# A change to a kernel

A Trainium2 kernel in raw Bass. Each change is traced through the code before it is run; then its result is given, and at the end why.

## The inputs

From the reference program:

~~~python
D_MODEL = 1024
BATCH = 1
SEQ = 256
DEPTH = 2
N_A_LAYERS = DEPTH // 2
N_B_LAYERS = DEPTH - N_A_LAYERS
N_DENSE_LAYERS = (DEPTH + 1) // 2
N_MOE_LAYERS = DEPTH // 2
HGRN_EXPAND = 128
HGRN_HEADS = D_MODEL // HGRN_EXPAND
HGRN_DK = HGRN_EXPAND
HGRN_DV = D_MODEL // HGRN_HEADS
HGRN_CHUNK = 64
SWA_HEAD_DIM = 64
SWA_Q_HEADS = D_MODEL // SWA_HEAD_DIM
SWA_KV_HEADS = 4
SWA_GROUP = SWA_Q_HEADS // SWA_KV_HEADS
WINDOW = 128
REL_BUCKETS = 32
REL_MAX_DIST = 128
D_FF_DENSE = 2816
N_EXPERTS = 8
TOP_K = 2
D_FF_EXPERT = 3584
MOE_BLOCK = 256
NORM_EPS = 1e-6
kernel_name = 'hybrid_hgrn2_swa_yoco_moe'
_drawn_inputs = setup_inputs
def setup_inputs(seed: int = 0) -> dict:
    key = jax.random.key(seed)
    ks = jax.random.split(key, 24)
    D = D_MODEL
    f32 = jnp.float32
    def w(k, shape, fan_in):
        return jax.random.normal(k, shape, f32) * (fan_in ** -0.5)
    def gain(k, shape):
        return 1.0 + 0.05 * jax.random.normal(k, shape, f32)
    q_width = SWA_Q_HEADS * SWA_HEAD_DIM
    kv_width = 2 * SWA_KV_HEADS * SWA_HEAD_DIM
    return {
        'x': jax.random.normal(ks[0], (BATCH, SEQ, D), f32),
        'hgrn_w_in': w(ks[1], (N_A_LAYERS, D, 4 * D), D),
        'hgrn_lb': 0.1 * jax.random.normal(ks[2], (DEPTH + 1, D), f32),
        'hgrn_gnorm': gain(ks[3], (N_A_LAYERS, HGRN_DV)),
        'hgrn_w_out': w(ks[4], (N_A_LAYERS, D, D), D),
        'swa_w_q': w(ks[5], (N_B_LAYERS, D, q_width), D),
        'swa_q_gain': gain(ks[6], (N_B_LAYERS, SWA_HEAD_DIM)),
        'swa_sink': jax.random.normal(ks[7], (N_B_LAYERS, SWA_Q_HEADS), f32),
        'swa_w_o': w(ks[8], (N_B_LAYERS, q_width, D), q_width),
        'kv_norm': gain(ks[9], (D,)),
        'kv_w': w(ks[10], (D, kv_width), D),
        'k_gain': gain(ks[11], (SWA_HEAD_DIM,)),
        'rel_bias': 0.5 * jax.random.normal(ks[12], (REL_BUCKETS, SWA_Q_HEADS), f32),
        'attn_norm': gain(ks[13], (DEPTH, D)),
        'ffn_norm': gain(ks[14], (DEPTH, D)),
        'ffn_w_gate': w(ks[15], (N_DENSE_LAYERS, D, D_FF_DENSE), D),
        'ffn_w_up': w(ks[16], (N_DENSE_LAYERS, D, D_FF_DENSE), D),
        'ffn_w_down': w(ks[17], (N_DENSE_LAYERS, D_FF_DENSE, D), D_FF_DENSE),
        'moe_router': w(ks[18], (N_MOE_LAYERS, D, N_EXPERTS), D),
        'moe_w_gate': w(ks[19], (N_MOE_LAYERS, N_EXPERTS, D, D_FF_EXPERT), D),
        'moe_w_up': w(ks[20], (N_MOE_LAYERS, N_EXPERTS, D, D_FF_EXPERT), D),
        'moe_w_down': w(ks[21], (N_MOE_LAYERS, N_EXPERTS, D_FF_EXPERT, D), D_FF_EXPERT),
    }
def setup_inputs(seed=0):
    import zlib
    import numpy as np
    out = dict(_drawn_inputs(seed))
    spreads = {}
    factors = {}
    for name, (base, spread) in spreads.items():
        noise = np.random.default_rng([zlib.crc32(name.encode()), seed]).standard_normal(out[name].shape)
        drawn = base * np.exp(spread * noise) if base else spread * noise
        out[name] = jnp.asarray(drawn.astype(out[name].dtype))
    for name, factor in factors.items():
        out[name] = (out[name] * factor).astype(out[name].dtype)
    return out
~~~

## The kernel

This version passes the check below. Parts that the changes do not touch are left out, as marked.

~~~python
import math
from contextlib import ExitStack
import numpy as np
import concourse.bass as bass
from concourse import mybir
P = 128
D = 1024
KT = D // P
T = 256
TT = T // P
HEADS, HD = 8, 128
CH = 64
NCH = T // CH
QH, KVH, AD = 16, 4, 64
# ... lines 15 to 17 left out
FF = 2816
E, FE = 8, 3584
FKT = FE // P
EPS = 1e-6
MASKED = -1e30
CW = 2048
RAW, SPLIT = 6, 3
LEAD = 2
N_IN, N_OUT, N_FF, N_DOWN, N_K, N_Q, N_V, N_O = 16, 4, 2 * FF // 256, FF // 256, 1, 4, 1, 4
C_OUT = N_IN
C_FF = C_OUT + N_OUT
C_DOWN = C_FF + N_FF
C_KV = C_DOWN + N_DOWN
C_Q = C_KV + N_K
C_V = C_Q + N_Q
C_O = C_V + N_V
C_MOE = C_O + N_O
CAP, GRPS, GTOK = 96, 3, 32
# ... lines 36 to 41 left out
K_ID, K_ANTI, K_TRI, K_STRICT, K_IOTA, K_HOT, K_MASK, K_END = 0, 128, 256, 640, 768, 896, 1280, 1664
# ... lines 43 to 66 left out
def build_program(nc, a, out):
# ... lines 68 to 70 left out
    MUL, ADD, SUB = ALU.mult, ALU.add, ALU.subtract
# ... lines 72 to 77 left out
    for part in (1, 0, 2, 3):
# ... lines 79 to 84 left out
    for half in range(2):
# ... lines 86 to 90 left out
        sup, half, kt = i // (2 * KT), i // KT % 2, i % KT
# ... lines 92 to 97 left out
    scratch = nc.dram_tensor("bias_rows", [QH, 3 * P], f32, kind="Internal").ap()
    slot_rows = nc.dram_tensor("slot_rows", [ROWS, D], f32, kind="Internal").ap()
    x_rows = slot_rows.rearrange("r (q d) -> (r q) d", q=4)
    ctx = ExitStack()
    with ctx:
        def sb(stack, name, shape, dt=f32):
            return stack.enter_context(nc.sbuf_tensor(name, shape, dt))
        def sem(name):
            return ctx.enter_context(nc.semaphore(name))
# ... lines 107 to 110 left out
        ht_hi = sb(ctx, "ht_hi", [P, KT, T], f32r)
        ht_lo = sb(ctx, "ht_lo", [P, KT, T], f32r)
        xs = sb(ctx, "xs", [P, TT, D])
        const = sb(ctx, "const", [P, K_END])
        vecs = sb(ctx, "vecs", [64, P])
        cols = sb(ctx, "cols", [P, 64])
        gain_row = sb(ctx, "gain_row", [P, D])
# ... lines 118 to 122 left out
        router = sb(ctx, "router", [P, KT, E])
        bias_row = sb(ctx, "bias_row", [QH, 3 * P])
        tok_sum = sb(ctx, "tok_sum", [P, 4, TT])
        tok_rstd = sb(ctx, "tok_rstd", [P, 4, TT])
# ... lines 127 to 129 left out
        minus_half = sb(ctx, "minus_half", [P, TT])
# ... lines 131 to 133 left out
        items = sb(ctx, "items", [1, 32], i32)
# ... lines 135 to 140 left out
        w_hi = sb(dense, "w_hi", [P, SPLIT, CW], f32r)
        w_lo = sb(dense, "w_lo", [P, SPLIT, CW], f32r)
# ... lines 143 to 182 left out
        sinkd = sb(s, "sinkd", [P, KVH, TT, GRP])
        rsum = sb(s, "rsum", [P, KVH, TT, GRP])
        s.close()
        dense.close()
        up_more = sb(ctx, "up_more", [P, UP_RING - RAW, CW])
# ... lines 188 to 194 stand in the diff
        quarters = sb(ctx, "quarters", [P, 4])
        passed = sb(ctx, "passed", [P, TT, 2, 44])
        block_of = sb(ctx, "block_of", [P, TT, 2])
        yb = sb(ctx, "yb", [CAP, D])
        pos = sb(ctx, "pos", [P, TT, 2])
        gate = sb(ctx, "gate", [P, TT, 2])
        end_sel = sb(ctx, "end_sel", [P, TT, 2, CAP])
        end_selT = sb(ctx, "end_selT", [CAP, T])
        s = ExitStack()
        e_silu = sb(s, "e_silu", [P, GRPS, 512])
        e_hid = sb(s, "e_hid", [P, GRPS, 512])
# ... lines 206 to 213 stand in the diff
        hot = sb(ctx, "hot", [P, TT, 2, E])
        mask = sb(ctx, "mask", [P, TT, E])
        rank = sb(ctx, "rank", [P, TT, E])
        big = sb(ctx, "big", [P, TT, E])
        more = sb(ctx, "more", [P, 2, E])
        over = sb(ctx, "over", [P, E + 1])
        which = sb(ctx, "which", [P, E + 1])
        ones = sb(ctx, "ones", [P, E + 1])
        base = sb(ctx, "base", [P, E])
# ... lines 223 to 226 left out
        itf = sb(ctx, "itf", [1, 32])
        banks = [ctx.enter_context(nc.psum_tensor(f"bank{i}", [P, 512], f32)) for i in range(8)]
# ... lines 229 to 231 left out
        split_ready = sem("split_ready")
        chunk_used = sem("chunk_used")
        tile_done = sem("tile_done")
        params_loaded = sem("params_loaded")
        router_loaded = sem("router_loaded")
        consts_loaded = sem("consts_loaded")
        x_loaded = [sem(f"x_loaded{t}") for t in range(TT)]
        stats_ready = sem("stats_ready")
        act_own = sem("act_own")
        dve_own = sem("dve_own")
# ... lines 242 to 244 left out
        turn_free = sem("turn_free")
        eps_ready = sem("eps_ready")
        rstd_ready = sem("rstd_ready")
# ... lines 248 to 254 left out
        h_part = sem("h_part")
        part_done = sem("part_done")
# ... lines 257 to 288 left out
        hid_ready = sem("hid_ready")
        mid_rounded = sem("mid_rounded")
        mid_split = sem("mid_split")
        kv_out = sem("kv_out")
        logits_full = sem("logits_full")
# ... lines 294 to 303 stand in the diff
        routed = sem("routed")
        first_sel = sem("first_sel")
        up_full = [sem(f"up_full{i}") for i in range(UP_RING)]
        dn_full = [sem(f"dn_full{i}") for i in range(DN_RING)]
        up_used = sem("up_used")
        dn_used = sem("dn_used")
        gathered = sem("gathered")
        x_ready = sem("x_ready")
# ... lines 312 to 334 left out
        def split_view(buf, c, width):
            return buf[:, c % SPLIT, :].rearrange("p (k c) -> p k c", c=width)
        def up_slot(i):
            k = i % UP_RING
            return raw[:, (C_MOE + k) % RAW, :] if k < RAW else up_more[:, k - RAW, :]
        LOGIT_BANKS = ([banks[2], banks[3], banks[0]], [banks[4], banks[5], banks[1]])
        OUT_BANKS = [[banks[2], banks[3]], [banks[0], banks[4]]]
        TURN_ATT = 2 + HEADS + 4 + TT + 4 + 4 * KVH
        GROUPS = ((0, 0), (0, 1), (1, 0), (1, 1))
        FRESH_1 = [banks[4], banks[5], banks[2], banks[3]]
# ... lines 345 to 351 stand in the diff
                sp.dma_start(h[:, t, :], a["x"][0][P * t:P * t + P, :]).then_inc(x_loaded[t], 16)
            loads = [
                (const[:, K_HOT:K_END], a["shape_constants"][:, K_HOT:K_END]),
                (rel[:, :], a["rel_bias"]),
                (gain_row[:, :], a["ffn_norm"][1:2, :].to_broadcast([P, D])),
                (gnorm[:, :], a["hgrn_gnorm"][0:1, :].to_broadcast([P, HD])),
                (qgain[:, :], a["swa_q_gain"][0:1, :].to_broadcast([P, AD])),
                (kgain[:, :], a["k_gain"].unsqueeze(0).to_broadcast([P, AD])),
                (sink[:, :], a["swa_sink"][0:1, :].to_broadcast([P, QH])),
            ]
            for c, src in enumerate(stream):
                if c == 4:
# ... lines 364 to 374 stand in the diff
                if c == 0:
                    sp.dma_start(dst[:, 0:4, :], src[:, 0:4, :]).then_inc(first_full, 16)
                    sp.dma_start(dst[:, 4:8, :], src[:, 4:8, :]).then_inc(raw_full[0], 16)
                else:
                    sp.dma_start(dst, src).then_inc(raw_full[c % RAW], 16)
            def load_up(e, i, used):
                if used is not None:
                    sp.wait_ge(up_used, used)
                    sp.sem_inc(sp_pace, 1)
                src = up_source(e, i)
                sp.dma_start(up_slot(i)[:, 0:src.shape[1]], src).then_inc(up_full[i % UP_RING], 16)
            def load_down(e, i, used):
                if used is not None:
                    sp.wait_ge(dn_used, used)
                    sp.sem_inc(sp_pace, 1)
                dst = dn[:, i % DN_RING, :].rearrange("p (k c) -> p k c", k=2)
                sp.dma_start(dst, down_source(e, i)).then_inc(dn_full[i % DN_RING], 16)
            for i in range(RAW):
                sp.wait_ge(split_ready, C_MOE - RAW + i + 1)
                load_up(0, i, None)
            sp.wait_ge(chunk_used, C_MOE)
            sp.wait_ge(h_part, 3 * 4)
# ... lines 397 to 421 left out
            for t in range(TT):
                for half in range(2):
                    cut = slice(512 * half, 512 * half + 512)
                    sp.wait_ge(combined, 2 * t + half + 1)
                    sp.dma_start(out[0][P * t:P * t + P, cut], h[:, t, cut]).then_inc(stored, 16)
            sp.wait_ge(stored, 16 * TT * 2)
        @block.gpsimd
        def _(pool):
            own = [0]
            def then(ins):
                own[0] += 1
                ins.then_inc(pool_own, 1)
                pool.wait_ge(pool_own, own[0])
            def inverse_root(i):
                pool.wait_ge(stats_ready, TT * i)
                mine = tok_rstd[:, i - 1, :]
                then(nc.gpsimd.tensor_scalar(mine, tok_sum[:, i - 1, :], 1.0 / D, EPS, MUL, ADD))
                nc.gpsimd.tensor_tensor(mine, mine, minus_half[:, :], ALU.pow).then_inc(rstd_ready, 1)
            then(nc.gpsimd.memset(minus_half[:, :], -0.5))
            inverse_root(1)
            keep = xs[:, :, :].rearrange("p t d -> p (t d)")
            then(nc.gpsimd.memset(keep, 1.0))
            nc.gpsimd.memset(keep.rearrange("p (c s) -> p c s", s=CH)[:, :, 0:1], 0.0).then_inc(keep_ready, 1)
            pool.wait_ge(proj_free, N_IN - 8)
            for t in range(TT):
                g = og[:, t, :].rearrange("p (h e) -> p h e", e=HD)
                nc.gpsimd.tensor_tensor(g, g, gnorm[:, :].unsqueeze(1).to_broadcast([P, HEADS, HD]), MUL).then_inc(og_ready, 1)
# ... lines 449 to 455 stand in the diff
            pool.wait_ge(rows_zeroed, 16)
            for t in range(TT):
                for i in range(2):
                    for c in range(4):
# ... lines 460 to 462 left out
                        nc.gpsimd.indirect_dma_start(out=x_rows, out_offset=to, in_=xs[:, t, 256 * c:256 * c + 256],
                                                     in_offset=None).then_inc(spread[t][i], 16)
            pool.wait_ge(routed, 1)
# ... lines 466 to 473 left out
            for i in range(2):
                for t in range(TT):
                    pool.wait_ge(fetched[t][i], 16)
                    rows = early[:, t, i, :]
# ... lines 478 to 482 left out
        def _(act):
            own = [0]
            nxt = [0]
            ta = [0]
            def then(ins):
                own[0] += 1
                ins.then_inc(act_own, 1)
                act.wait_ge(act_own, own[0])
            def round_chunk(c, slot_raw, raw_count, slot):
                act.wait_ge(raw_full[slot_raw], raw_count)
                if not (isinstance(c, int) and c < SPLIT):
                    act.wait_ge(chunk_used, c - (SPLIT - 1))
                nc.scalar.activation(w_hi[:, slot, :], raw[:, slot_raw, :], ACT.Copy).then_inc(hi_ready, 1)
# ... lines 496 to 500 left out
            def head_roots(at, n, width, count):
                act.wait_ge(ssq_ready, count)
                nc.scalar.activation(rstd[:, at:at + n], ssq[:, at:at + n], ACT.Sqrt, bias=eps[:, :], scale=1.0 / width).then_inc(root_ready, 1)
            def norm_stats(i, tiles=range(TT)):
# ... lines 505 to 511 stand in the diff
                for k in range(4):
                    kt = 4 * half + k
                    ins = nc.scalar.activation(hi[:, kt, P * t:P * t + P], FRESH_2[group][:, P * k:P * k + P], ACT.Copy,
                                               scale=cols[:, gain_at + kt:gain_at + kt + 1])
                ins.then_inc(fresh_hi, 1)
            def turn_split(hi):
                for u in range(4):
                    act.wait_ge(turned, ta[0] + 1)
                    bank = turn[ta[0] % 2]
                    nc.scalar.activation(hi[:, 2 * u:2 * u + 2, :], bank[:, :].rearrange("p (k t) -> p k t", k=2),
                                         ACT.Copy).then_inc(turn_hi, 1)
                    ta[0] += 1
            act.dma_start(const[:, 0:P], a["shape_constants"][:, 0:P]).then_inc(ident_loaded, 16)
# ... lines 525 to 529 left out
            act.dma_start(const[:, P:K_HOT], a["shape_constants"][:, P:K_HOT]).then_inc(consts_loaded, 16)
# ... lines 531 to 534 left out
            def round_x(pairs):
                for u in pairs:
                    act.wait_ge(fresh_turned, u + 1)
                    for k in range(2):
                        kt = 2 * u + k
                        ins = nc.scalar.activation(ht_hi[:, kt, :], FRESH_1[u][:, T * k:T * k + T], ACT.Copy,
                                                   scale=cols[:, kt:kt + 1])
# ... lines 542 to 558 left out
            for c in range(N_IN):
# ... lines 560 to 571 left out
                part, i = divmod(c, 4)
                if part == 0:
                    act.wait_ge(feat_free, c + 1)
                    rows = fT[:, 2 * i:2 * i + 2, :].rearrange("p h t -> p (h t)")
# ... lines 576 to 629 left out
            rows = bass.AP(tensor=scratch.tensor, offset=first.offset, ap=[[1, P], [3 * P, QH], [1, 2 * P]])
# ... lines 631 to 634 left out
            for t in range(TT):
                mine = tok_rstd[:, 2, t:t + 1]
# ... lines 637 to 657 left out
            def att_round(g):
                use = ta[0] + 4 * g + 3
                act.wait_ge(turned, use + 1)
                nc.scalar.activation(ht_hi[:, 2 * g:2 * g + 2, :],
                                     turn[use % 2][:, :].rearrange("p (k t) -> p k t", k=2), ACT.Copy).then_inc(turn_hi, 1)
            for g in range(KVH):
# ... lines 664 to 668 left out
                for hh in range(GRP):
                    nc.scalar.activation(pr[:, hh, :], l[0][:, P * hh:P * hh + P], ACT.Exp, bias=negm[:, g, 0, hh:hh + 1],
                                         accum_out=rsum[:, g, 0, hh:hh + 1])
# ... lines 672 to 676 left out
                if g == 0:
                    act.wait_ge(chunk_used, C_V + 1)
                    for t in range(TT):
                        nc.scalar.activation(vt[:, t, :], banks[1][:, 256 * t:256 * t + 256], ACT.Copy,
                                             scale=tok_rstd[:, 2, t:t + 1]).then_inc(kv_out, 1)
            att_round(KVH - 2)
            round_to(C_O + 3)
            att_round(KVH - 1)
# ... lines 685 to 692 stand in the diff
            assert ta[0] == TURN0 and nxt[0] == C_MOE
            act.wait_ge(routed, 1)
            n_items = act.value_load(items[0:1, 16:17], min_val=E, max_val=MAX_ITEMS)
            with act.Fori(0, n_items) as n:
                for sup, (_, w) in enumerate(SUPERS):
                    act.wait_ge(up_used, n * N_UP + (2 * sup + 1) * KT)
                    if sup:
                        act.wait_ge(e_hid_ready, n * (2 * GRPS) + GRPS)
# ... lines 701 to 705 left out
                nc.scalar.activation(yb[GTOK:2 * GTOK, 768:1024], banks[6][CAP:P, 256:512], ACT.Copy).then_inc(yb_ready, 1)
                act.wait_ge(yb_ready, n * 2 + 3)
                act.sem_inc(act_pace, 1)
                act.dma_start(slot_rows[bass.ds(n * CAP, CAP), :], yb[:, :]).then_inc(y_stored, 16)
# ... lines 710 to 712 left out
        def _(dve):
# ... lines 714 to 716 left out
            def then(ins):
                own[0] += 1
                ins.then_inc(dve_own, 1)
                dve.wait_ge(dve_own, own[0])
# ... lines 721 to 728 left out
            def fresh_rest(hi, lo, gain_at, lo_at, group):
                t, half = group
                dve.wait_ge(fresh_hi, lo_at + 2 * t + half + 1)
                for k in range(4):
                    kt = 4 * half + k
# ... lines 734 to 748 left out
            def turn_copy(dst, part=None):
                dve.wait_ge(turned, td[0] + 1)
                src = turn[td[0] % 2][:, :] if part is None else turn[td[0] % 2][:, 0:part]
                if len(dst.shape) == 3:
                    src = src.rearrange("p (a b) -> p a b", a=dst.shape[1])
                nc.vector.tensor_copy(dst, src).then_inc(turn_free, 1)
                td[0] += 1
            def add_part(c, done, group, bank, scale):
                t, half = group
                if group == (1, 1):
                    dve.wait_ge(chunk_used, c + 1)
                else:
                    dve.wait_ge(part_done, done + 2 * t + half + 1)
                part = h[:, t, 512 * half:512 * half + 512]
                if scale is None:
                    nc.vector.tensor_tensor(part, part, bank[:, :], ADD).then_inc(h_part, 1)
                else:
                    nc.vector.scalar_tensor_tensor(out=part, in0=bank[:, :], scalar=scale, in1=part, op0=MUL, op1=ADD).then_inc(h_part, 1)
# ... lines 767 to 888 left out
            for i in range(2):
                dve.wait_ge(root_ready, i + 1)
                part = rstd[:, 4 * TT * i:4 * TT * i + 4 * TT]
# ... lines 892 to 908 left out
            add = lambda t, half: add_part(C_FF - 1, 0, (t, half), banks[2 * t + half], None)
            rest = lambda t, half: fresh_rest(ht_hi, ht_lo, 16, LO_FFN, (t, half))
            add(0, 0)
            add(0, 1)
            add(1, 0)
            rest(0, 0)
            add(1, 1)
            rest(0, 1)
            rest(1, 0)
            rest(1, 1)
            rest_to(C_FF + 1)
# ... lines 920 to 925 stand in the diff
                else:
                    dve.wait_ge(hid_ready, b)
                dve.wait_ge(chunk_used, g + 1)
                nc.vector.tensor_tensor(ff_silu[:, b % 2, :].rearrange("p (k t) -> p k t", k=2),
                                        banks[2 * (b % 2)][:, :].rearrange("p (k t) -> p k t", k=2),
                                        rstd_row[:, :].unsqueeze(1).to_broadcast([P, 2, T]), MUL).then_inc(gate_scaled, 1)
                rest_to(g + 1 + LEAD)
                if b >= 1:
                    dve.wait_ge(mid_rounded, b)
                    nc.vector.tensor_tensor(mid_lo[:, 2 * b - 2:2 * b, :], ff_hid[:, (b - 1) % 2, :].rearrange("p (k t) -> p k t", k=2),
                                            plain(mid_hi[:, 2 * b - 2:2 * b, :]), SUB).then_inc(mid_split, 1)
                dve.wait_ge(silu_ready, b + 1)
                dve.wait_ge(chunk_used, g + 2)
# ... lines 939 to 942 left out
            nc.vector.tensor_tensor(mid_lo[:, 2 * b - 2:2 * b, :], ff_hid[:, (b - 1) % 2, :].rearrange("p (k t) -> p k t", k=2),
                                    plain(mid_hi[:, 2 * b - 2:2 * b, :]), SUB).then_inc(mid_split, 1)
            rest_to(C_KV)
            down_to = [[banks[4], banks[5]], [banks[2], banks[3]]]
            add = lambda t, half: add_part(C_KV - 1, 3, (t, half), down_to[t][half], tok_rstd[:, 1, t:t + 1])
# ... lines 948 to 976 left out
            def query_norms(half):
# ... lines 978 to 980 left out
                for t in range(TT):
                    at = QH * half + 8 * t
                    part = rstd[:, at:at + 8]
# ... lines 984 to 989 left out
            for t in range(TT):
                dve.wait_ge(turned, td[0] + 1)
                for i in range(2):
                    rows = slice(AD * i, AD * i + AD)
# ... lines 994 to 1022 left out
            def att_rest(g):
                dve.wait_ge(turn_hi, rounded[0] + 1)
                nc.vector.tensor_tensor(ht_lo[:, 2 * g:2 * g + 2, :], turn[td[0] % 2][:, :].rearrange("p (k t) -> p k t", k=2),
                                        plain(ht_hi[:, 2 * g:2 * g + 2, :]), SUB).then_inc(turn_free, 1)
# ... lines 1027 to 1034 left out
            for g in range(KVH):
                if g == KVH - 1:
                    rest_to(C_O + 2)
                for u in range(3):
                    turn_copy(pTs[g % 2][:, 4 * u:4 * u + 4, :])
                if g + 1 < KVH:
                    normalise(g + 1)
                if g + 2 < KVH:
                    largest(g + 2)
                if g == KVH - 1:
# ... lines 1045 to 1064 stand in the diff
            nc.vector.tensor_scalar(base[:, :], iota8, float(CAP), None, MUL)
# ... lines 1066 to 1108 stand in the diff
            then(nc.vector.tensor_tensor(whose[:, :, :], more[0:1, :, :], row8.unsqueeze(1).to_broadcast([1, 2, E]), MUL))
            then(nc.vector.tensor_tensor(it[:, :, :, :], along(nth[:, :, :]),
# ... lines 1111 to 1124 stand in the diff
            then(nc.vector.tensor_reduce(block_of[:, :, :].rearrange("p t i -> p (t i)"), passed[:, :, :, :].rearrange("p t i s -> p (t i) s"), AX.X, ADD))
            then(nc.vector.scalar_tensor_tensor(out=block_of[:, :, :], in0=block_of[:, :, :], scalar=float(CAP), in1=pos[:, :, :], op0=MUL, op1=ADD))
            nc.vector.tensor_tensor(slot[:, :, :, :].rearrange("p t i c -> p (t i) c"), every_choice(block_of[:, :, :]).to_broadcast([P, 2 * TT, 4]),
                                    quarters[:, :].unsqueeze(1).to_broadcast([P, 2 * TT, 4]), ADD).then_inc(slots_ready, 1)
            then(nc.vector.tensor_scalar(end_base[:, :], which[:, E:E + 1], float(CAP), float(CAP * (E - 1)), MUL, ADD))
            then(nc.vector.tensor_scalar(end_pos[:, :, :], pos[:, :, :], end_base[:, :], None, SUB))
            nc.vector.tensor_scalar(in_end[:, :, :], end_pos[:, :, :], 0.0, None, ALU.is_ge)
            then(nc.vector.tensor_scalar(away[:, :, :], pos[:, :, :], -1.0, float(ZERO_ROW), MUL, ADD))
# ... lines 1133 to 1135 left out
            dve.wait_ge(routed, 1)
# ... lines 1137 to 1143 left out
            with dve.Fori(0, n_items) as n:
                for sup, (_, w) in enumerate(SUPERS):
                    dve.wait_ge(up_used, n * N_UP + (2 * sup + 2) * KT)
# ... lines 1147 to 1163 left out
            for t in range(TT):
                for half in range(2):
                    part = h[:, t, 512 * half:512 * half + 512]
# ... lines 1167 to 1169 left out
        def _(pe):
            tp = [0]
            ident = const[:, K_ID:K_ID + P]
            def product(dst, st, mv, first, last):
                nc.tensor.matmul(dst, st[0], mv[0], start=first, stop=False)
                nc.tensor.matmul(dst, st[0], mv[1], start=False, stop=False)
                return nc.tensor.matmul(dst, st[1], mv[0], start=False, stop=last)
# ... lines 1177 to 1182 left out
            def turn_rows(rows, quarters=range(4)):
                for u in quarters:
                    bank = turn_bank()
                    for k in range(2):
                        for t in range(TT):
                            kt = 2 * u + k
                            ins = nc.tensor.transpose(bank[:, 256 * k + P * t:256 * k + P * t + P],
                                                      rows(t)[:, P * kt:P * kt + P], ident)
                    ins.then_inc(turned, 1)
            def turn_fresh(t, half, at):
                pe.wait_ge(h_part, at + 2 * t + half + 1)
                bank = FRESH_2[(t, half)]
                for k in range(4):
                    kt = 4 * half + k
# ... lines 1197 to 1396 left out
            def attend(g, turned_by):
# ... lines 1398 to 1400 left out
                for hh in range(GRP):
                    row, at = AD * (hh % 2), 256 * (hh // 2)
# ... lines 1403 to 1413 left out
            attended = []
            def project_out(i):
                pe.wait_ge(turn_free, attended[i])
                to_rows(C_O + i, D, 2, 2 * i, KT, ht_hi, ht_lo, lambda t, q: OUT_BANKS[t][q][:, :], None, "parts")
            for g in range(KVH):
# ... lines 1419 to 1421 left out
                if g == KVH - 1:
                    project_out(1)
                attend(g, turned_by)
                attended.append(tp[0])
                if g == KVH - 2:
# ... lines 1427 to 1466 stand in the diff
                for j in range(GRPS):
                    for c in range(4):
                        ins = nc.tensor.matmul(out_banks[j][GTOK * c:GTOK * c + GTOK, 0:w], xT[:, j, kt, :],
                                               chunk[:, c], start=kt == 0, stop=kt == KT - 1)
                ins.then_inc(up_used, 1)
            def down_products(i):
                for half in range(2):
                    q = 2 * i + half
                    sup, m = (0, q) if q < 16 else (1, q - 16)
                    for j in range(GRPS):
                        for c in range(4):
                            d, g = (j, c) if c < GRPS else (GRPS, j)
                            ins = nc.tensor.matmul(banks[6 + j // 2][GTOK * c:GTOK * c + GTOK, 256 * (j % 2):256 * (j % 2) + 256],
                                                   hidT[sup][:, g, m, :],
                                                   dn[:, i % DN_RING, D * half + 256 * d:D * half + 256 * d + 256],
# ... lines 1482 to 1493 stand in the diff
                for i in range(N_UP):
                    sup, phase, kt = i // (2 * KT), i // KT, i % KT
                    w = SUPERS[sup][1]
                    if phase == 2 and kt == 0:
                        pe.wait_ge(e_silu_ready, n * (2 * GRPS) + GRPS)
                    if phase == 3 and kt == 0:
                        pe.wait_ge(e_hid_ready, n * (2 * GRPS) + GRPS)
                    pe.wait_ge(up_full[i % UP_RING], n * (16 * N_UP // UP_RING) + 16 * (i // UP_RING + 1))
                    up_products(banks[0:GRPS] if phase % 2 == 0 else banks[GRPS:2 * GRPS], i, w)
                for i in range(N_DN):
                    if i == 0:
                        pe.wait_ge(yb_ready, n * 2 + 1)
                        pe.wait_ge(hidT_ready, n * (2 * GRPS) + GRPS)
                    if i == 8:
                        pe.wait_ge(hidT_ready, n * (2 * GRPS) + 2 * GRPS)
# ... lines 1509 to 1534 left out
~~~

## The check

Each version is built for the chip and then run in the instruction-level simulator with its race detector on. The run must end, and the outputs must be finite and agree with the reference within bounds. A version can fail by a data race, a semaphore race, a deadlock, NaN or inf, wrong values, a read of memory that it has not written, or a refusal by the build. The simulator fills memory that was never written with NaN and refuses most reads of bytes that still belong to an earlier tile.

## Change 1, to the kernel above

~~~diff
--- before.py
+++ after.py
@@ -188,7 +188,6 @@
         dn = sb(ctx, "dn", [P, DN_RING, CW])
         xT = sb(ctx, "xT", [P, GRPS, KT, GTOK])
         sel = sb(ctx, "sel", [P, TT, CAP])
-        sel1 = sb(ctx, "sel1", [P, TT, 2, CAP])
         xr = sb(ctx, "xr", [P, GRPS, D // 4])
         slot = sb(ctx, "slot", [P, TT, 2, 4], u32)
         steps = sb(ctx, "steps", [P, 44])
@@ -206,8 +205,7 @@
         hidT = [sb(s, f"hidT{i}", [P, GRPS, n // GTOK, GTOK]) for i, (at, n) in enumerate(SUPERS)]
         s.close()
         hnT = sb(ctx, "hnT", [P, KT, T])
-        lg = sb(ctx, "lg", [P, TT, E])
-        lgT = sb(ctx, "lgT", [E, T])
+        rank0 = sb(ctx, "rank0", [P, TT, E])
         top = sb(ctx, "top", [P, TT, 8])
         topi = sb(ctx, "topi", [P, TT, 8], u32)
         topf = sb(ctx, "topf", [P, TT, 2])
@@ -294,10 +292,15 @@
         negm_ready = sem("negm_ready")
         exps_ready = sem("exps_ready")
         probs_ready = sem("probs_ready")
-        hn_ready = sem("hn_ready")
+        hn_ready = [sem(f"hn_ready{t}") for t in range(TT)]
+        router_scaled = sem("router_scaled")
+        raw_turned = sem("raw_turned")
+        rows_turned_act = sem("rows_turned_act")
+        rows_turned_dve = sem("rows_turned_dve")
         logit_full = sem("logit_full")
-        lgT_ready = sem("lgT_ready")
         mask_ready = sem("mask_ready")
+        counted = sem("counted")
+        gained = sem("gained")
         rank_full = sem("rank_full")
         gap_ready = sem("gap_ready")
         gap_exp = sem("gap_exp")
@@ -345,7 +348,17 @@
         FRESH_2 = {(0, 0): banks[6], (0, 1): banks[7], (1, 0): banks[4], (1, 1): banks[5]}
         LO_FFN, LO_KV, LO_Q = 4, 8, 12
         END_BANKS = [banks[1], banks[2], banks[5], banks[0]]
-        TURN0 = TURN_ATT + 4
+        TURN0 = TURN_ATT
+        H_MOE = 8
+        RAW_TURN = {(0, 0): banks[1], (0, 1): banks[5], (1, 0): banks[6], (1, 1): banks[7]}
+        LOGITS = [banks[2][:, 0:E], banks[1][:, 0:E]]
+        RANKS = [banks[0][:, E * t:E * t + E] for t in range(TT)]
+        COUNTS = banks[2][:, 2 * E:3 * E]
+        def normal_rows(t, c):
+            quarter = lambda row: row.rearrange("p (m c i) -> p m c i", c=4, i=GTOK)[:, :, c, :]
+            return nc.vector.scalar_tensor_tensor(out=xs[:, t, 256 * c:256 * c + 256].rearrange("p (m i) -> p m i", i=GTOK),
+                                               in0=quarter(h[:, t, :]), scalar=tok_rstd[:, 3, t:t + 1],
+                                               in1=quarter(gain_row[:, :]), op0=MUL, op1=MUL)
         @block.sync
         def _(sp):
             for t in range(TT):
@@ -364,11 +377,7 @@
                     for param, values in loads:
                         sp.dma_start(param, values).then_inc(params_loaded, 16)
                 if c == C_FF + 4:
-                    rows = a["moe_router"][0].rearrange("(q m c i) e -> q m i c e", m=4, c=4, i=GTOK)
-                    for m in range(4):
-                        part = router[GTOK * m:GTOK * m + GTOK, :, :].rearrange("p (c q) e -> p q c e", c=4)
-                        for q in range(2):
-                            sp.dma_start(part[:, q], rows[q, m]).then_inc(router_loaded, 16)
+                    sp.dma_start(router[:, :, :], a["moe_router"][0].rearrange("(k p) e -> p k e", p=P)).then_inc(router_loaded, 16)
                 if c >= RAW:
                     sp.wait_ge(split_ready, c - RAW + 1)
                 dst = raw[:, c % RAW, :].rearrange("p (k c) -> p k c", k=src.shape[1])
@@ -449,7 +458,18 @@
             inverse_root(2)
             inverse_root(3)
             nc.gpsimd.memset(kT[:, :, :, :].rearrange("p i g t -> p (i g t)"), 0.0).then_inc(keys_zeroed, 1)
-            inverse_root(4)
+            for t in range(TT):
+                if t == 1:
+                    for half in range(2):
+                        pool.wait_ge(h_part, H_MOE + 2 + half + 1)
+                        cut = slice(512 * half, 512 * half + 512)
+                        by_block = lambda row: row.rearrange("p (m c i) -> p m c i", c=4, i=GTOK)
+                        nc.gpsimd.tensor_tensor(xs[:, 1, :].rearrange("p (c m i) -> p m c i", c=4, i=GTOK)[:, 4 * half:4 * half + 4],
+                                                by_block(h[:, 1, cut]), by_block(gain_row[:, cut]), MUL).then_inc(gained, 1)
+                pool.wait_ge(stats_ready, TT * 3 + t + 1)
+                mine = tok_rstd[:, 3, t:t + 1]
+                then(nc.gpsimd.tensor_scalar(mine, tok_sum[:, 3, t:t + 1], 1.0 / D, EPS, MUL, ADD))
+                nc.gpsimd.tensor_tensor(mine, mine, minus_half[:, 0:1], ALU.pow).then_inc(rstd_ready, 1)
             pool.wait_ge(chunk_used, C_MOE)
             nc.gpsimd.memset(yb[:, :], 0.0).then_inc(yb_ready, 1)
             pool.wait_ge(slots_ready, 1)
@@ -505,7 +525,8 @@
                 for t in tiles:
                     if i:
                         act.wait_ge(h_part, 4 * (i - 1) + 2 * t + 2)
-                    nc.scalar.activation(xs[:, t, :], h[:, t, :], ACT.Square, accum_out=tok_sum[:, i, t:t + 1]).then_inc(stats_ready, 1)
+                    spare = hidT[0][:, 0:2, :, :].rearrange("p g m t -> p (g m t)") if i == 3 else xs[:, t, :]
+                    nc.scalar.activation(spare, h[:, t, :], ACT.Square, accum_out=tok_sum[:, i, t:t + 1]).then_inc(stats_ready, 1)
             def fresh_round(hi, gain_at, turned_at, group):
                 t, half = group
                 act.wait_ge(fresh_turned, turned_at + 2 * t + half + 1)
@@ -685,8 +706,19 @@
             ta[0] += 4 * KVH
             assert ta[0] == TURN_ATT
             round_to(C_MOE - 1)
-            norm_stats(3)
-            ta[0] += 4
+            def rows_copy(group):
+                t, half = group
+                act.wait_ge(raw_turned, 2 * t + half + 1)
+                nc.scalar.activation(hnT[:, 4 * half:4 * half + 4, P * t:P * t + P],
+                                     RAW_TURN[group][:, :].rearrange("p (k t) -> p k t", k=4), ACT.Copy).then_inc(rows_turned_act, 1)
+            norm_stats(3, [0])
+            rows_copy((0, 0))
+            rows_copy((0, 1))
+            rows_copy((1, 0))
+            norm_stats(3, [1])
+            act.wait_ge(gained, 2)
+            act.wait_ge(rstd_ready, 3 + TT)
+            nc.scalar.activation(xs[:, 1, :], xs[:, 1, :], ACT.Copy, scale=tok_rstd[:, 3, 1:2]).then_inc(hn_ready[1], 1)
             act.wait_ge(gap_ready, 1)
             nc.scalar.activation(gate[:, :, 1:2], gate[:, :, 1:2], ACT.Exp).then_inc(gap_exp, 1)
             nc.scalar.activation(warm[:, :], eps[:, :], ACT.Silu)
@@ -920,6 +952,10 @@
             for b in range(FF // 256):
                 g = C_FF + 2 * b
                 rest_to(g + LEAD)
+                if b == 4:
+                    dve.wait_ge(router_loaded, 16)
+                    nc.vector.tensor_tensor(router[:, :, :], router[:, :, :], cols[:, 24:32].unsqueeze(2).to_broadcast([P, KT, E]),
+                                            MUL).then_inc(router_scaled, 1)
                 if b == 0:
                     copy_row(1)
                     dve.wait_ge(row_ready, 2)
@@ -1045,20 +1081,9 @@
                     rest_to(C_O + 3)
                 att_rest(g)
             rest_to(C_MOE - 1)
-            for t in range(TT):
-                for half in range(2):
-                    add_part(C_MOE - 1, 6, (t, half), OUT_BANKS[t][half], None)
-            dve.wait_ge(rstd_ready, 4)
-            for c in range(4):
-                quarter = lambda row: row.rearrange("p (m c i) -> p m c i", c=4, i=GTOK)[:, :, c, :]
-                for t in range(TT):
-                    ins = nc.vector.scalar_tensor_tensor(out=xs[:, t, 256 * c:256 * c + 256].rearrange("p (m i) -> p m i", i=GTOK),
-                                                         in0=quarter(h[:, t, :]), scalar=tok_rstd[:, 3, t:t + 1],
-                                                         in1=quarter(gain_row[:, :]), op0=MUL, op1=MUL)
-                if c % 2:
-                    ins.then_inc(hn_ready, 1)
-            for u in range(4):
-                turn_copy(hnT[:, 2 * u:2 * u + 2, :])
+            add = lambda t, half: add_part(C_MOE - 1, 6, (t, half), OUT_BANKS[t][half], None)
+            add(0, 0)
+            add(0, 1)
             iota8 = const[:, K_IOTA:K_IOTA + E]
             nc.vector.memset(ones[:, :], 1.0)
             nc.vector.memset(over[:, :], 0.0)
@@ -1066,43 +1091,57 @@
             nc.vector.tensor_scalar(steps[:, :], const[:, K_IOTA:K_IOTA + 44], float(GTOK), float(GTOK), MUL, ADD)
             nc.vector.tensor_scalar(quarters[:, :], const[:, K_IOTA:K_IOTA + 4], float(GTOK), None, MUL)
             then(nc.vector.tensor_scalar(late[:, :], iota8, -1.0, float(E - 1), MUL, ADD))
-            dve.wait_ge(logit_full, 1)
-            nc.vector.tensor_copy(lgT[:, :], banks[0][0:E, 0:T]).then_inc(lgT_ready, 1)
-            dve.wait_ge(logit_full, 2)
-            then(nc.vector.tensor_copy(lg[:, :, :], banks[3][:, 0:TT * E].rearrange("p (t e) -> p t e", e=E)))
-            for t in range(TT):
-                ins = nc.vector.max(out=top[:, t, :], in_=lg[:, t, :])
+            add(1, 0)
+            dve.wait_ge(rstd_ready, 4)
+            for c in range(4):
+                ins = normal_rows(0, c)
+            ins.then_inc(hn_ready[0], 1)
+            add(1, 1)
+            dve.wait_ge(raw_turned, 4)
+            nc.vector.tensor_copy(hnT[:, 4:8, P:T], RAW_TURN[1, 1][:, :].rearrange("p (k t) -> p k t", k=4)).then_inc(rows_turned_dve, 1)
+            def choose(t):
+                dve.wait_ge(logit_full, t + 1)
+                then(nc.vector.max(out=top[:, t, :], in_=LOGITS[t]))
+                then(nc.vector.max_index(out=topi[:, t, :], in_max=top[:, t, :], in_values=LOGITS[t]))
+                then(nc.vector.tensor_copy(topf[:, t, :], topi[:, t, 0:2]))
+                then(nc.vector.tensor_tensor(hot[:, t, :, :], iota8.unsqueeze(1).to_broadcast([P, 2, E]),
+                                             topf[:, t, :].unsqueeze(2).to_broadcast([P, 2, E]), ALU.is_equal))
+                nc.vector.tensor_tensor(mask[:, t, :], hot[:, t, 0, :], hot[:, t, 1, :], ADD).then_inc(mask_ready, 1)
+            def first_rows(t):
+                dve.wait_ge(mask_ready, t + 1)
+                dve.wait_ge(rank_full, t + 1)
+                then(nc.vector.tensor_copy(rank0[:, t, :], RANKS[t]))
+                nc.vector.tensor_scalar(sel[:, t, :], const[:, K_IOTA:K_IOTA + CAP], rank0[:, t, 0:1], mask[:, t, 0:1],
+                                        ALU.is_equal, MUL).then_inc(first_sel, 1)
+            choose(0)
+            first_rows(0)
+            choose(1)
+            first_rows(1)
+            dve.wait_ge(rank_full, 3)
+            for i in range(2):
+                ins = nc.vector.tensor_scalar(more[:, i, :], COUNTS, float(CAP * (i + 1)), None, ALU.is_gt)
             then(ins)
-            for t in range(TT):
-                ins = nc.vector.max_index(out=topi[:, t, :], in_max=top[:, t, :], in_values=lg[:, t, :])
-            then(ins)
-            then(nc.vector.tensor_copy(topf[:, :, :], topi[:, :, 0:2]))
-            every_choice = lambda ap: ap.rearrange("p t i -> p (t i)").unsqueeze(2)
-            then(nc.vector.tensor_tensor(hot[:, :, :, :].rearrange("p t i e -> p (t i) e"), iota8.unsqueeze(1).to_broadcast([P, 2 * TT, E]),
-                                         every_choice(topf[:, :, :]).to_broadcast([P, 2 * TT, E]), ALU.is_equal))
-            nc.vector.tensor_tensor(mask[:, :, :], hot[:, :, 0, :], hot[:, :, 1, :], ADD).then_inc(mask_ready, 1)
-            nc.vector.tensor_tensor(gate[:, :, 1:2], top[:, :, 1:2], top[:, :, 0:1], SUB).then_inc(gap_ready, 1)
-            dve.wait_ge(rank_full, 1)
-            ranks = banks[1][:, 0:TT * E].rearrange("p (t e) -> p t e", e=E)
-            for i in range(2):
-                ins = nc.vector.tensor_scalar(more[:, i, :], banks[1][:, TT * E:TT * E + E], float(CAP * (i + 1)), None, ALU.is_gt)
-            nc.vector.tensor_scalar(big[:, :, :], ranks, float(CAP), float(CAP), ALU.is_ge, MUL)
-            then(nc.vector.tensor_tensor(rank[:, :, :], ranks, base[:, :].unsqueeze(1).to_broadcast([P, TT, E]), ADD))
             then(nc.vector.tensor_tensor(over[:, 1:E + 1], more[:, 0, :], more[:, 1, :], ADD))
             then(nc.vector.tensor_tensor_scan(which[:, :], ones[:, :], over[:, :], 0.0, MUL, ADD))
+            nc.vector.tensor_scalar(itf[0:1, 16:17], which[0:1, E:E + 1], float(E), None, ADD)
+            then(nc.vector.tensor_scalar(itf[0:1, 17:18], which[0:1, E:E + 1], float(E - 1), None, ADD))
+            nc.vector.tensor_copy(items[0:1, 16:18], itf[0:1, 16:18]).then_inc(counted, 1)
+            for j in range(GRPS):
+                dve.wait_ge(gathered, j + 1)
+                nc.vector.transpose(xT[:, j, :, :].rearrange("p k t -> p (k t)"), banks[GRPS + j][:, 0:256]).then_inc(x_ready, 1)
+            every_choice = lambda ap: ap.rearrange("p t i -> p (t i)").unsqueeze(2)
+            nc.vector.tensor_scalar(big[:, :, :], rank0[:, :, :], float(CAP), float(CAP), ALU.is_ge, MUL)
+            then(nc.vector.tensor_tensor(rank[:, :, :], rank0[:, :, :], base[:, :].unsqueeze(1).to_broadcast([P, TT, E]), ADD))
+            dve.wait_ge(rstd_ready, 3 + TT)
+            then(nc.vector.tensor_tensor(gate[:, :, 0:1], top[:, :, 1:2], top[:, :, 0:1], SUB))
+            nc.vector.tensor_tensor(gate[:, :, 1:2], gate[:, :, 0:1], tok_rstd[:, 3, :].unsqueeze(2), MUL).then_inc(gap_ready, 1)
             then(nc.vector.tensor_tensor(late[:, :], late[:, :], which[:, 0:E], ADD))
             then(nc.vector.tensor_tensor(big[:, :, :], big[:, :, :], late[:, :].unsqueeze(1).to_broadcast([P, TT, E]), MUL))
             then(nc.vector.tensor_tensor(rank[:, :, :], rank[:, :, :], big[:, :, :], ADD))
             then(nc.vector.tensor_tensor(hot[:, :, :, :], hot[:, :, :, :], rank[:, :, :].unsqueeze(2).to_broadcast([P, TT, 2, E]), MUL))
             then(nc.vector.tensor_reduce(pos[:, :, :].rearrange("p t i -> p (t i)"), hot[:, :, :, :].rearrange("p t i e -> p (t i) e"), AX.X, ADD))
-            then(nc.vector.tensor_tensor(sel1[:, :, :, :].rearrange("p t i c -> p (t i) c"),
-                                         const[:, K_IOTA:K_IOTA + CAP].unsqueeze(1).to_broadcast([P, 2 * TT, CAP]),
-                                         every_choice(pos[:, :, :]).to_broadcast([P, 2 * TT, CAP]), ALU.is_equal))
-            nc.vector.tensor_tensor(sel[:, :, :], sel1[:, :, 0, :], sel1[:, :, 1, :], ADD).then_inc(first_sel, 1)
             row8 = const[0:1, K_IOTA:K_IOTA + 8]
             along = lambda v: v.unsqueeze(1).to_broadcast([1, 8, 2, E])
-            nc.vector.tensor_scalar(itf[0:1, 16:17], which[0:1, E:E + 1], float(E), None, ADD)
-            nc.vector.tensor_scalar(itf[0:1, 17:18], which[0:1, E:E + 1], float(E - 1), None, ADD)
             nc.vector.tensor_copy(itf[0:1, 0:8], row8)
             nc.vector.tensor_scalar(nth[:, 0, :], which[0:1, 0:E], 0.0, None, ADD)
             nc.vector.tensor_scalar(nth[:, 1, :], which[0:1, 0:E], 1.0, None, ADD)
@@ -1111,14 +1150,11 @@
                                          row8.unsqueeze(2).unsqueeze(3).to_broadcast([1, 8, 2, E]), ALU.is_equal))
             then(nc.vector.tensor_tensor(it[:, :, :, :], it[:, :, :, :], along(whose[:, :, :]), MUL))
             then(nc.vector.tensor_reduce(itf[0:1, 8:16], it[:, :, :, :].rearrange("p n i e -> p n (i e)"), AX.X, ADD))
-            nc.vector.tensor_copy(items[0:1, 0:18], itf[0:1, 0:18])
+            nc.vector.tensor_copy(items[0:1, 0:16], itf[0:1, 0:16])
             dve.wait_ge(gap_exp, 1)
             then(nc.vector.tensor_scalar(gate[:, :, 0:1], gate[:, :, 1:2], 1.0, None, ADD))
             then(nc.vector.reciprocal(gate[:, :, 0:1], gate[:, :, 0:1]))
             nc.vector.tensor_tensor(gate[:, :, 1:2], gate[:, :, 1:2], gate[:, :, 0:1], MUL).then_inc(routed, 1)
-            for j in range(GRPS):
-                dve.wait_ge(gathered, j + 1)
-                nc.vector.transpose(xT[:, j, :, :].rearrange("p k t -> p (k t)"), banks[GRPS + j][:, 0:256]).then_inc(x_ready, 1)
             assert td[0] == TURN0 and nxt[0] == C_MOE
             then(nc.vector.tensor_tensor(passed[:, :, :, :].rearrange("p t i s -> p (t i) s"), every_choice(pos[:, :, :]).to_broadcast([P, 2 * TT, 44]),
                                          steps[:, :].unsqueeze(1).to_broadcast([P, 2 * TT, 44]), ALU.is_ge))
@@ -1427,40 +1463,70 @@
                     pe.wait_ge(exps_ready, KVH)
                     project_out(0)
             assert tp[0] == TURN_ATT
-            for i in range(2, N_O):
-                project_out(i)
-            since = tp[0]
-            for u in range(4 + 1):
-                if u < 4:
-                    pe.wait_ge(hn_ready, 1 + u // 2)
-                    turn_rows(lambda t: xs[:, t, :], [u])
-                if u >= 1:
-                    pe.wait_ge(turn_free, since + u)
-                    if u == 1:
-                        pe.wait_ge(router_loaded, 16 * 8)
-                    for k in (2 * u - 2, 2 * u - 1):
-                        ins = nc.tensor.matmul(banks[0][0:E, 0:T], router[:, k, :], hnT[:, k, :],
-                                               start=k == 0, stop=k == KT - 1)
-            ins.then_inc(logit_full, 1)
-            pe.wait_ge(lgT_ready, 1)
-            for t in range(TT):
-                ins = nc.tensor.transpose(banks[3][:, E * t:E * t + E], lgT[:, P * t:P * t + P], const[0:E, K_ID:K_ID + E])
-            ins.then_inc(logit_full, 1)
+            def finish_out(t, q):
+                tok, cut = slice(P * t, P * t + P), slice(512 * q, 512 * q + 512)
+                for i in (2, 3):
+                    if t == q == 0:
+                        pe.wait_ge(turn_free, attended[i])
+                        pe.wait_ge(split_ready, C_O + i + 1)
+                    wh, wl = split_view(w_hi, C_O + i, D), split_view(w_lo, C_O + i, D)
+                    for k in range(2):
+                        kt = 2 * i + k
+                        ins = product(OUT_BANKS[t][q][:, :], (ht_hi[:, kt, tok], ht_lo[:, kt, tok]), (wh[:, k, cut], wl[:, k, cut]),
+                                      False, kt == KT - 1)
+                    if (t, q) == (1, 1):
+                        ins.then_inc(chunk_used, 1)
+                if (t, q) != (1, 1):
+                    ins.then_inc(part_done, 1)
+            def turn_raw(t, half):
+                pe.wait_ge(h_part, H_MOE + 2 * t + half + 1)
+                for k in range(4):
+                    kt = 4 * half + k
+                    ins = nc.tensor.transpose(RAW_TURN[t, half][:, P * k:P * k + P], h[:, t, P * kt:P * kt + P], ident)
+                ins.then_inc(raw_turned, 1)
+            def route(t, kts):
+                for k in kts:
+                    ins = nc.tensor.matmul(LOGITS[t], hnT[:, k, P * t:P * t + P], router[:, k, :], start=k == 0, stop=k == KT - 1)
+                    if k == KT - 1:
+                        ins.then_inc(logit_full, 1)
+            before, every = const[:, K_STRICT:K_STRICT + P], const[:, K_TRI + 2 * P:K_TRI + 3 * P]
+            finish_out(0, 0)
+            finish_out(0, 1)
+            finish_out(1, 0)
+            turn_raw(0, 0)
+            turn_raw(0, 1)
+            finish_out(1, 1)
+            turn_raw(1, 0)
+            pe.wait_ge(router_scaled, 1)
+            pe.wait_ge(rows_turned_act, 2)
+            route(0, range(0, 4))
+            turn_raw(1, 1)
+            route(0, range(4, 8))
+            pe.wait_ge(rows_turned_act, 3)
+            route(1, range(0, 4))
+            pe.wait_ge(rows_turned_dve, 1)
+            route(1, range(4, 8))
             pe.wait_ge(mask_ready, 1)
-            before, every = const[:, K_STRICT:K_STRICT + P], const[:, K_TRI + 2 * P:K_TRI + 3 * P]
-            m = [mask[:, t, :] for t in range(TT)]
-            r = [banks[1][:, E * i:E * i + E] for i in range(3)]
-            nc.tensor.matmul(r[0], before, m[0], start=True, stop=True)
-            nc.tensor.matmul(r[1], every, m[0], start=True, stop=False)
-            nc.tensor.matmul(r[1], before, m[1], start=False, stop=True)
-            nc.tensor.matmul(r[2], every, m[0], start=True, stop=False)
-            nc.tensor.matmul(r[2], every, m[1], start=False, stop=True).then_inc(rank_full, 1)
-            def gather(j):
-                for t in range(TT):
-                    for c in range(4):
-                        ins = nc.tensor.matmul(banks[GRPS + j][GTOK * c:GTOK * c + GTOK, 0:256], sel[:, t, GTOK * j:GTOK * j + GTOK],
-                                               xs[:, t, 256 * c:256 * c + 256], start=t == 0, stop=t == TT - 1)
-                ins.then_inc(gathered, 1)
+            nc.tensor.matmul(RANKS[0], before, mask[:, 0, :], start=True, stop=True).then_inc(rank_full, 1)
+            nc.tensor.matmul(RANKS[1], every, mask[:, 0, :], start=True, stop=False)
+            nc.tensor.matmul(COUNTS, every, mask[:, 0, :], start=True, stop=False)
+            def gather(t, j):
+                for c in range(4):
+                    ins = nc.tensor.matmul(banks[GRPS + j][GTOK * c:GTOK * c + GTOK, 0:256], sel[:, t, GTOK * j:GTOK * j + GTOK],
+                                           xs[:, t, 256 * c:256 * c + 256], start=t == 0, stop=t == TT - 1)
+                if t == TT - 1:
+                    ins.then_inc(gathered, 1)
+            pe.wait_ge(first_sel, 1)
+            pe.wait_ge(hn_ready[0], 1)
+            for j in range(GRPS):
+                gather(0, j)
+            pe.wait_ge(mask_ready, 2)
+            nc.tensor.matmul(RANKS[1], before, mask[:, 1, :], start=False, stop=True).then_inc(rank_full, 1)
+            nc.tensor.matmul(COUNTS, every, mask[:, 1, :], start=False, stop=True).then_inc(rank_full, 1)
+            pe.wait_ge(first_sel, 2)
+            pe.wait_ge(hn_ready[1], 1)
+            for j in range(GRPS):
+                gather(1, j)
             def up_products(out_banks, i, w):
                 kt = i % KT
                 chunk = up_slot(i)[:, 0:4 * w].rearrange("p (m c i) -> p c m i", c=4, i=2 * GTOK)
@@ -1482,12 +1548,8 @@
                                                    start=i + half == 0 and j != 1, stop=i == N_DN - 1 and half == 1,
                                                    skip_group_check=True)
                 ins.then_inc(dn_used, 1)
-            pe.wait_ge(first_sel, 1)
-            pe.wait_ge(hn_ready, 2)
-            for j in range(GRPS):
-                gather(j)
             assert tp[0] == TURN0
-            pe.wait_ge(routed, 1)
+            pe.wait_ge(counted, 1)
             n_items = pe.value_load(items[0:1, 16:17], min_val=E, max_val=MAX_ITEMS)
             with nc.Fori(0, n_items, engines=bass.OrderedEngineSet([pe.engine]), hint_back_edge=True) as n:
                 pe.wait_ge(x_ready, n + GRPS)
~~~

### Trace

1. Hunks, in order.
- `sel1` goes. `lg` and `lgT` go, and `rank0` [P,2,8] arrives.
- Semaphores: `hn_ready` becomes a list, `lgT_ready` goes, and eight names are added.
- New constants are `TURN0 = TURN_ATT`, `H_MOE`, `RAW_TURN` (banks 1, 5, 6, 7), `LOGITS` (banks 2, 1), `RANKS` (bank 0), `COUNTS` (bank 2) and `normal_rows`.
- SP: the router loads in one DMA, 16 counts.
- Pool: `inverse_root(4)` becomes a per-tile loop, which also writes `xs[:, 1, :]` from `h` and `gain_row`.
- ACT: the Square output for i == 3 goes to `hidT[0]`. `rows_copy` and the final scaling of `xs[:, 1, :]` are new.
- DVE: the router is scaled at b == 4. The adds are split up, with `choose`, `first_rows` and the reordered count and ranking.
- PE: `finish_out`, `turn_raw`, `route`, staged ranks, a per-tile `gather`, and a wait on `counted`.

2. Removed names. `lg`, `lgT`, `lgT_ready` and `sel1` have no remaining printed use. `hn_ready` is indexed at both increments and both waits. The old router loads gave 8 × 16 counts, awaited as `16 * 8`. The new one gives 16, and DVE waits for `router_loaded, 16`. Counts agree.

3. The chunk counts in `finish_out`. Does `chunk_used` still reach C_MOE? The increment for `(t, q) == (1, 1)` stands inside `for i in (2, 3)`, so it fires twice, as the two removed `project_out` calls would. `part_done` rises once for each of the other three groups, and `add_part` waits 7, 8, 9 with `done` = 6. For the last chunk, rounding needs `chunk_used` at C_O+1, which `project_out(0)` provides before `finish_out` starts. No cycle here.

4. The h_part, stats and rstd chain. `turn_raw(0,0)` waits for 9 and `turn_raw(1,1)` for 12; DVE adds in the order (0,0), (0,1), (1,0), (1,1), giving 9 to 12. ACT's first Square waits 4·2+0+2 = 10 and brings `stats_ready` to 7. Pool at t = 0 waits for 2·3+0+1 = 7, and `rstd_ready` becomes 4. DVE passes `rstd_ready, 4`, runs `normal_rows(0, c)`, then `add(1, 1)`. At t = 1 Pool waits for 11 and 12 on `h_part`, then for `stats_ready` 8, and `rstd_ready` becomes 5 = 3+TT. ACT copies three groups first, needing only `raw_turned` 3, which needs `h_part` 11. The waits can all be met.

5. The new Pool operands. The lines are
`xs[:, 1, :].rearrange("p (c m i) -> p c m i", c=4, i=GTOK)[:, 4 * half:4 * half + 4]` as output, and `by_block(h[:, 1, cut]), by_block(gain_row[:, cut])` as inputs, with `row.rearrange("p (m c i) -> p m c i", c=4, i=GTOK)`. Are the shapes equal?
- Input: the cut has 512 columns, so m = 512/(4·32) = 4, and each input is [128, 4, 4, 32] in the order p, m, c, i.
- Output: 1024 columns with c = 4 and i = 32 give m = 8. The rearranged view is [128, 4, 8, 32] in the order p, c, m, i.
- half = 0: the slice `0:4` falls on dim 1, which is c, of size 4. It keeps everything: [128, 4, 8, 32], 1024 elements per partition against 512 in each input.
- half = 1: the slice `4:8` falls on a dim of size 4. It is empty or out of range.

A view with m before c would have given [128, 8, 4, 32], where the slice picks four m blocks and matches the inputs. The line as printed keeps c first. Both trips run in Python while the program is being built, so the mismatch is met there, before any simulation.

6. Could the builder let it through? An elementwise instruction writes one output element per input element. The Trainium skill's page on DVE scalar operands and write accounting says that a count other than the destination pattern promises hangs a Vector instruction; it says nothing so exact for Pool. The half = 1 slice beyond the dimension has no legal operand at all. No printed line reshapes either side, so the finding stands.

7. PSUM bank 0. `RANKS[0]` ends with `.then_inc(rank_full, 1)`, and the next PE instruction starts `RANKS[1]`, also in bank 0. DVE's `first_rows(0)` waits for `rank_full, 1` and copies `RANKS[0]` out. Does anything order that copy against the `RANKS[1]` matmul? PE's next wait is `first_sel, 1`, which stands after both remaining matmuls. The PSUM page of the Trainium skill asks for guards by bank and quadrant, since different columns of one bank still collide. The matmul may finish before DVE begins, but no wait says so. This is a possible bank conflict, on timing, and it would show only at run time.

8. Accumulation. `RANKS[1]` is left open while gathers write banks 3, 4 and 5, and nothing else starts a group in bank 0 until its second matmul. `COUNTS` starts in bank 2 after `LOGITS[0]` is complete; DVE's reads of those logits precede `mask_ready` 1, which PE awaits. The start clears written-bits, not data, so `RANKS[0]` keeps its values.

9. Reuse of banks. `LOGITS[0]` overwrites bank 2 after `h_part` 9, DVE's read of that bank. `LOGITS[1]` overwrites bank 1 after `rows_turned_act` ≥ 2, past ACT's copy of group (0,0). Gathers into bank 5 come after ACT's copy of (0,1), and into banks 3 and 4 after h_part 10 and 11. Closed by those waits. The earlier readers of banks 6 and 7 lie behind `turn_free, attended[i]`.

10. Square's spare output. `hidT[0][:, 0:2, :, :]` holds 2 · 16 · 32 = 1024 elements, taking `SUPERS[0]` as 512 columns from `q < 16`, which matches `h[:, t, :]`. It lies past 12 KiB of `e_silu` and `e_hid`, while `hnT` takes only 8 KiB of that reused area. The small tensors behind it, as printed, do not reach it.

11. Scaled gap. `gate[:, :, 1:2]` takes `tok_rstd[:, 3, :].unsqueeze(2)`, shape [P, 2, 1] on both sides, after `rstd_ready` 5. Whether `cols[:, 24:32]` carries the layer-1 gain rests on left-out lines.

12. Weighing. The shape fault in step 5 is certain on every schedule and is met while the Pool block is built. The bank 0 overlap in step 7 depends on timing and could be met only if the build succeeded. The forecast is that the builder refuses the `gained` tensor_tensor, whose output slice cuts c instead of m.

Verdict before the run: the build refuses it (chance of passing: 12 in 100).

### Result

The version failed with a data race.

~~~text
PsumBankConflict: PSUM bank conflict (core 0): DVE READ(bank0) and the earlier PE WRITE(bank0) both use PSUM bank 0, partitions 0-31, and nothing orders them: the earlier instruction is PE instruction #2828 and engine DVE is only synchronized with PE instructions through #2827.
Prior Instruction I-5311 :  PE Matmult out=[dt.float32@bank0_set+8:[[512, 128], [1, 8]]] in=[dt.float32@mask_set:[[16, 128], [1, 8]], dt.float32@const_set+512:[[1664, 128], [1, 128]]] start_tensor_calc=True stop_tensor_calc=False tile_size=(128, 128) tile_position=(0, 0) 
Current Instruction I-2077 : DVE TensorCopy wait:S[rank_full]>=1 out=[dt.float32@rank0_set:[[16, 128], [1, 8]]] in=[dt.float32@bank0_set:[[512, 128], [1, 8]]]  update:S[dve_own]++1
~~~

## Trying a fix

Step 7 found it: PE #2828, the start matmul of `RANKS[1]` at bank0+8, is unordered against the DVE copy into `rank0`, whose `rank_full` 1 reaches only #2827. The first count must cover both bank 0 matmuls, so it moves to the second.

~~~diff
--- before.py
+++ after.py
@@ -1508,6 +1508,6 @@
             route(1, range(4, 8))
             pe.wait_ge(mask_ready, 1)
-            nc.tensor.matmul(RANKS[0], before, mask[:, 0, :], start=True, stop=True).then_inc(rank_full, 1)
-            nc.tensor.matmul(RANKS[1], every, mask[:, 0, :], start=True, stop=False)
+            nc.tensor.matmul(RANKS[0], before, mask[:, 0, :], start=True, stop=True)
+            nc.tensor.matmul(RANKS[1], every, mask[:, 0, :], start=True, stop=False).then_inc(rank_full, 1)
             nc.tensor.matmul(COUNTS, every, mask[:, 0, :], start=True, stop=False)
             def gather(t, j):
~~~

Count 1 now follows both bank 0 writes. The next write there waits for `first_sel` 1, after the DVE copy, and the `COUNTS` start touches only bank 2, so the conflict closes. The totals of `rank_full` stay 1, 2, 3 and no wait moves, so no deadlock is added. The remaining risk is a second fault hidden behind the first, such as the Pool output view doubted in step 5, which the build evidently accepted. Chance of passing: 80 in 100.

The patched version passed the check.

The run confirms that with `rank_full` 1 on the first `RANKS[1]` matmul this conflict is gone and no other fault shows; the patched version was not run on a chip. The fault is cured by order. It gives up the overlap of the DVE copy of `RANKS[0]` with that matmul. A PE wait for `first_sel` 1 ahead of that matmul would also order them, but would hold the first `COUNTS` matmul back too.

## Why change 1 failed

The deciding rule, from the Trainium skill's PSUM page, is that two engines need ordering per bank and quadrant, whatever the columns. Before the change all ranks shared bank 1, but `rank_full` rose only on the last of the five matmuls. That page measures error 1004 and corrupted reads when such accesses overlap, so on a chip the run can end with that error and wrong data (not run).

The trace in hindsight. Step 7 found the exact pair and the missing wait, but called it "a possible bank conflict, on timing". The checker asks for an order, not an overlap, so the report was due on any schedule that got there.

Step 5 went wrong, step 6 upheld it, and together they decided the forecast. Step 5 claimed that the output slice of `xs[:, 1, :]` cuts c rather than m, so that the shapes differ, and step 12 called the fault certain. The build went through, and the patched version keeps that line unchanged and passed, so the refusal is refuted. A view with m ahead of c is [128, 8, 4, 32], whose slice of four blocks fits the [128, 4, 4, 32] inputs, as step 5 itself noted. `normal_rows`, which pairs the same two layouts, was a cue that m ahead of c is what the line must do. The line as printed names c first only in the group `(c m i)` that it splits; the view it makes is `p m c i`, with m ahead of c, which step 5 misread. Step 12 then ranked this above the well-supported step 7.

Step 8's remark that `RANKS[0]` keeps its data is right, but does not bear on two engines using one bank.

Two smaller slips did not decide anything. Step 1 counts eight added semaphore names, but besides the `hn_ready` list there are six. Step 9 gives `h_part` 11 for bank 4, but `OUT_BANKS[1][1]` is bank 4, whose reader `add(1, 1)` brings 12; PE awaits that 12 in `turn_raw(1, 1)`, so the gather is still ordered.

To carry over. When one matmul's increment is moved ahead of further matmuls, check each of those still to come: one that writes the PSUM bank and quadrant the released reader uses, even in other columns, must wait for that reader. The second `RANKS[1]` matmul does so through `first_sel` 1; the first did not.
